# A change to a kernel

A Trainium2 kernel in Tile. Each change is traced through the code before it is run; then its result is given, and at the end why.

## The inputs

From the reference program:

~~~python
D_MODEL = 1024
BATCH = 1
SEQ = 2048
DEPTH = 1
GRID_W = 64
CTX_LEN = 256
N_MIXERS = 3
EPS = 1e-6
D_FF = -(-8 * D_MODEL // (3 * 256)) * 256
D_RNN = (4 * D_MODEL // 3) // 256 * 256
LRU_BLOCK_W = 128
LRU_BLOCKS = D_RNN // LRU_BLOCK_W
LRU_C = 8.0
CONV_W = 4
CONV_LEFT = 2
NA_HEAD_DIM = 64
NA_HEADS = D_MODEL // NA_HEAD_DIM
WIN_ROWS = 8
WIN_COLS = 16
HG_DK = 128
HG_HEADS = D_MODEL // HG_DK
HG_DV = D_MODEL // HG_HEADS
HG_CHUNK = 64
kernel_name = 'hybrid_rglru_natten_hgrn2_prefix_trunk'
_drawn_inputs = setup_inputs
def setup_inputs(seed: int = 0) -> dict:
    key = jax.random.key(seed)
    ks = iter(jax.random.split(key, 32))
    def nrm(shape, scale):
        return scale * jax.random.normal(next(ks), shape, jnp.float32)
    n_a, n_b, n_c = [len(range(kind, DEPTH, N_MIXERS)) for kind in range(N_MIXERS)]
    u = jax.random.uniform(next(ks), (n_a, 2, D_RNN), jnp.float32, 0.9, 0.999)
    s = u ** (1.0 / LRU_C)
    inp = {}
    inp['x'] = nrm((BATCH, SEQ, D_MODEL), 1.0)
    inp['c'] = nrm((BATCH, D_MODEL), 1.0)
    inp['ctx'] = nrm((BATCH, CTX_LEN, D_MODEL), 1.0)
    inp['c_ctx'] = nrm((D_MODEL,), 1.0)
    inp['mod_w'] = nrm((DEPTH, D_MODEL, 6 * D_MODEL), D_MODEL ** -0.5)
    inp['mod_b'] = nrm((DEPTH, 6 * D_MODEL), 0.02)
    inp['norm_mix_g'] = 1.0 + nrm((DEPTH, D_MODEL), 0.02)
    inp['norm_ffn_g'] = 1.0 + nrm((DEPTH, D_MODEL), 0.02)
    inp['ffn_w_gu'] = nrm((DEPTH, D_MODEL, 2 * D_FF), D_MODEL ** -0.5)
    inp['ffn_w_down'] = nrm((DEPTH, D_FF, D_MODEL), D_FF ** -0.5)
    inp['lru_w_in'] = nrm((n_a, D_MODEL, 2 * D_RNN), D_MODEL ** -0.5)
    inp['lru_conv_w'] = nrm((n_a, CONV_W, D_RNN), CONV_W ** -0.5)
    inp['lru_conv_b'] = nrm((n_a, D_RNN), 0.02)
    inp['lru_gate_w'] = nrm((n_a, 2, 2, LRU_BLOCKS, LRU_BLOCK_W, LRU_BLOCK_W), LRU_BLOCK_W ** -0.5)
    inp['lru_gate_b'] = nrm((n_a, 2, 2, D_RNN), 0.02)
    inp['lru_lambda'] = jnp.log(s) - jnp.log1p(-s)
    inp['lru_w_out'] = nrm((n_a, D_RNN, D_MODEL), D_RNN ** -0.5)
    inp['na_w_qkv'] = nrm((n_b, D_MODEL, 3 * D_MODEL), D_MODEL ** -0.5)
    inp['na_q_norm_g'] = 1.0 + nrm((n_b, NA_HEAD_DIM), 0.02)
    inp['na_k_norm_g'] = 1.0 + nrm((n_b, NA_HEAD_DIM), 0.02)
    inp['na_rpb'] = nrm((n_b, NA_HEADS, 2 * WIN_ROWS - 1, 2 * WIN_COLS - 1), 0.05)
    inp['na_w_o'] = nrm((n_b, D_MODEL, D_MODEL), D_MODEL ** -0.5)
    inp['hg_w_in'] = nrm((n_c, D_MODEL, 5 * D_MODEL), D_MODEL ** -0.5)
    inp['hg_lb_logits'] = nrm((DEPTH, D_MODEL), 0.1)
    inp['hg_norm_g'] = 1.0 + nrm((n_c, HG_DV), 0.02)
    inp['hg_w_o'] = nrm((n_c, D_MODEL, D_MODEL), D_MODEL ** -0.5)
    return inp
def setup_inputs(seed=0):
    import zlib
    import numpy as np
    out = dict(_drawn_inputs(seed))
    spreads = {}
    factors = {'ctx': 3.35, 'norm_mix_g': 3.055, 'norm_ffn_g': 8.0, 'lru_gate_b': 8.0}
    for name, (base, spread) in spreads.items():
        noise = np.random.default_rng([zlib.crc32(name.encode()), seed]).standard_normal(out[name].shape)
        drawn = base * np.exp(spread * noise) if base else spread * noise
        out[name] = __import__('jax').numpy.asarray(drawn.astype(out[name].dtype))
    for name, factor in factors.items():
        out[name] = (out[name] * factor).astype(out[name].dtype)
    return out
~~~

## The kernel

This version passes the check below.

~~~python
import concourse.bass as bass
import concourse.tile as tile
from concourse import mybir
from concourse.masks import make_identity
F32 = mybir.dt.float32
F32R = mybir.dt.float32r
I32 = mybir.dt.int32
AF = mybir.ActivationFunctionType
ALU = mybir.AluOpType
PSUM = bass.MemoryType.PSUM
P = 128
D = 1024
KD = D // P
R = 1280
NB = R // P
FF = 2816
NF = FF // P
T = 2048
C = 512
NC_ = T // C
TC = 256
EPS = 1e-6
LRU_C = 8.0
class ByTag:
    def __init__(self, pools, groups):
        self.pool = {t: p for p, g in zip(pools, groups) for t in g}
    def tile(self, shape, dtype, *, tag, **kw):
        return self.pool[tag].tile(shape, dtype, tag=tag, **kw)
class Trunk:
    def __init__(self, tc, io):
        self.tc, self.nc, self.io = tc, tc.nc, io
        self.last_table = None
    def table(self, ins):
        if self.last_table is not None:
            self.tc.add_manual_dep(
                ins.ins, self.last_table,
                mybir.DependencyInfo(mybir.DependencyClass.NoSync, mybir.DependencyReason.DATA),
                reason="order of activation tables")
        self.last_table = ins.ins.name
        return ins
    def act(self, out, in_, func, bias=0.0, scale=1.0):
        return self.table(self.nc.scalar.activation(out, in_, func, bias=bias, scale=scale))
    def split_w(self, raw, name, eng_h=None, eng_l=None):
        nc = self.nc
        n = raw.shape[-1]
        pool, b = (self.wp, 3) if n == 1024 else (self.te, 2)
        h = pool.tile([P, n], F32R, tag=f"wh{n}", name=f"wh_{name}", bufs=b)
        l = pool.tile([P, n], F32R, tag=f"wl{n}", name=f"wl_{name}", bufs=b)
        if eng_h == "v":
            nc.vector.tensor_copy(h, raw)
        else:
            nc.scalar.copy(h, raw)
        (eng_l or nc.vector).tensor_tensor(out=l, in0=raw, in1=h.bitcast(F32), op=ALU.subtract)
        return h, l
    def unit(self, src, name, **kw):
        n = src.shape[-1]
        pool, b = (self.wp, 3) if n == 1024 else (self.te, 1)
        with self.tc.high_priority(offset=self.w_off):
            raw = pool.tile([P, n], F32, tag=f"raw{n}", name=f"raw_{name}", bufs=b)
            self.nc.sync.dma_start(raw, src)
            return self.split_w(raw, name, **kw)
    def mm3(self, ps, w, x, first, last, shared=False):
        mm = self.nc.tensor.matmul
        mm(ps, w[0], x[0], start=first, stop=False, skip_group_check=shared)
        mm(ps, w[0], x[1], start=False, stop=False, skip_group_check=shared)
        mm(ps, w[1], x[0], start=False, stop=last, skip_group_check=shared)
    def bank(self, name, n=C):
        t = self.pp.tile([P, C], F32, tag="ps", name=name, bufs=7)
        return t[:, :n]
    def rstd_of(self, ss, name):
        nc = self.nc
        n = ss.shape[-1]
        sm = lambda s, dt=F32: self.sp.tile([P, n], dt, tag=f"rs_{s}{n}", name=f"{name}_{s}", bufs=2)
        m, y, q, sh = sm("m"), sm("y"), sm("q"), sm("i", I32)
        v = nc.vector
        v.tensor_scalar(out=m, in0=ss, scalar1=1.0 / D, scalar2=EPS, op0=ALU.mult, op1=ALU.add)
        v.tensor_scalar(out=sh, in0=m.bitcast(I32), scalar1=1, scalar2=None, op0=ALU.arith_shift_right)
        v.tensor_scalar(out=y.bitcast(I32), in0=sh, scalar1=-1, scalar2=0x5F3759DF, op0=ALU.mult, op1=ALU.add)
        for _ in range(3):
            v.tensor_tensor(out=q, in0=y, in1=y, op=ALU.mult)
            v.tensor_tensor(out=q, in0=q, in1=m, op=ALU.mult)
            v.tensor_scalar(out=q, in0=q, scalar1=-0.5, scalar2=1.5, op0=ALU.mult, op1=ALU.add)
            v.tensor_tensor(out=y, in0=y, in1=q, op=ALU.mult)
        return y
    def spread(self, y, name):
        nc = self.nc
        n = y.shape[-1]
        diag = self.sp.tile([P, n, P], F32, tag="diag", name=f"{name}_diag", bufs=1)
        nc.vector.tensor_tensor(
            out=diag, in0=self.ident.unsqueeze(1).broadcast_to((P, n, P)),
            in1=y.unsqueeze(2).broadcast_to((P, n, P)), op=ALU.mult)
        ps = self.bank(f"{name}_bc", n * P)
        nc.tensor.matmul(ps, self.ones, diag.rearrange("p n t -> p (n t)"), start=True, stop=True)
        return ps
    def bc_sbuf(self, ps, name):
        n = ps.shape[-1]
        bc = self.sp.tile([P, C], F32, tag="bc", name=f"bc{name}", bufs=2)[:, :n]
        self.nc.scalar.copy(bc, ps)
        return bc
    def constants(self):
        nc, cp, io = self.nc, self.cp, self.io
        self.ident = cp.tile([P, P], F32, name="ident")
        make_identity(nc, self.ident)
        self.ones = cp.tile([P, P], F32, name="ones")
        nc.vector.memset(self.ones, 1.0)
        def load(key, shape):
            t = cp.tile(list(shape), F32, name=f"c_{key}")
            nc.sync.dma_start(t, io[key])
            return t
        cc = load("cc", (P, KD, 2))
        self.mod_b = load("mod_b", (P, 48))
        self.g_mix = load("g_mix", (P, KD))
        self.g_ffn = load("g_ffn", (P, KD))
        self.sc = cp.tile([P, KD, 2], F32, name="silu_c")
        self.act(self.sc, cc, AF.Silu)
        self.mb1 = cp.tile([P, 48], F32, name="mod_b1")
        nc.vector.tensor_scalar_add(self.mb1, self.mod_b, 1.0)
    def constants_rest(self):
        nc, cp, io = self.nc, self.cp, self.io
        def load(key, shape):
            t = cp.tile(list(shape), F32, name=f"c_{key}")
            nc.sync.dma_start(t, io[key])
            return t
        self.conv_w = load("conv_w", (P, NB, 4))
        self.conv_b = load("conv_b", (P, NB))
        self.gate_b = load("gate_b", (P, 2, 2, NB))
        lam = load("lam", (P, 2 * NB))
        v = nc.vector
        t = lambda s: cp.tile([P, 2 * NB], F32, name=f"sp_{s}")
        m, e, z, z2, p = t("m"), t("e"), t("z"), t("z2"), t("p")
        v.tensor_scalar(out=m, in0=lam, scalar1=-1.0, scalar2=0.0, op0=ALU.mult, op1=ALU.max)
        v.tensor_scalar(out=e, in0=lam, scalar1=-1.0, scalar2=None, op0=ALU.mult)
        v.tensor_tensor(out=e, in0=e, in1=lam, op=ALU.min)
        self.act(e, e, AF.Exp)
        v.tensor_scalar_add(z2, e, 2.0)
        v.reciprocal(z2, z2)
        v.tensor_tensor(out=z, in0=e, in1=z2, op=ALU.mult)
        v.tensor_tensor(out=z2, in0=z, in1=z, op=ALU.mult)
        v.memset(p, 2.0 / 17)
        for k in range(15, 0, -2):
            v.tensor_tensor(out=p, in0=p, in1=z2, op=ALU.mult)
            v.tensor_scalar_add(p, p, 2.0 / k)
        v.tensor_tensor(out=p, in0=p, in1=z, op=ALU.mult)
        v.tensor_tensor(out=p, in0=p, in1=m, op=ALU.add)
        self.c_a = cp.tile([P, 2, NB], F32, name="c_a")
        self.c_t = cp.tile([P, 2, NB], F32, name="c_t")
        v.tensor_scalar_mul(self.c_a.rearrange("p d n -> p (d n)"), p, -LRU_C)
        v.tensor_scalar_mul(self.c_t.rearrange("p d n -> p (d n)"), p, 0.5 * LRU_C)
        self.state = cp.tile([P, 2, NB], F32, name="state")
        self.halo = cp.tile([P, NB, 4], F32, name="halo")
        self.edge = cp.tile([P, NB, 3, 2], F32, name="edge")
    def mod_first(self):
        nc = self.nc
        self.A = self.cp.tile([P, KD, 2], F32, name="A_mix")
        self.B = self.cp.tile([P, KD, 2], F32, name="B_mix")
        z = self.wp.tile([P, KD, P], F32, tag="raw1024", name="mod_z", bufs=3)
        nc.gpsimd.memset(z, 0.0)
        st = self.te.tile([P, KD, P], F32R, tag="xtok", name="mod_st", bufs=1)
        nc.vector.tensor_copy(z[:, :, 0:2], self.sc)
        nc.vector.tensor_copy(st, z)
        nc.vector.tensor_tensor(out=st[:, :, 2:4], in0=self.sc, in1=st[:, :, 0:2].bitcast(F32), op=ALU.subtract)
        sel = self.cp.tile([P, 2], F32, name="sel")
        nc.vector.tensor_tensor(out=sel, in0=self.ident[:, 0:2], in1=self.ident[:, 2:4], op=ALU.add)
        self.mod_st, self.sel = st, sel
    def mod_quarter(self, q):
        nc, st, sel = self.nc, self.mod_st, self.sel
        ps = self.bank(f"ps_mod{q}")
        for k in range(KD):
            raw = self.tp.tile([P, C], F32, tag="i", name=f"raw_modf{q}_{k}", bufs=self.ni)
            nc.sync.dma_start(raw, self.io["mod_f"][q, k])
            h = self.te.tile([P, C], F32R, tag="uh", name=f"wh_modf{q}_{k}", bufs=self.nu)
            l = self.te.tile([P, C], F32R, tag="ul", name=f"wl_modf{q}_{k}", bufs=self.nu)
            nc.scalar.copy(h, raw)
            (nc.gpsimd if q and k % 2 else nc.vector).tensor_tensor(out=l, in0=raw, in1=h.bitcast(F32), op=ALU.subtract)
            for w in (h, l):
                nc.tensor.matmul(ps, st[:, k, :], w, start=(k == 0 and w is h), stop=(k == KD - 1 and w is l))
        rows = self.tp.tile([P, C], F32, tag="g", name=f"mod_rows{q}", bufs=2)
        nc.scalar.copy(rows, ps)
        pc = self.pp.tile([P, C], F32, tag="st", name=f"ps_modc{q}", bufs=1)[:, :8].rearrange("p (i s) -> p i s", s=2)
        for i in range(4):
            nc.tensor.matmul(pc[:, i, :], rows[:, i * P : (i + 1) * P], sel,
                             start=(i == 0), stop=(i == 3), skip_group_check=True)
        kb, part = (q // 2) * 4, q % 2
        ks = slice(kb, kb + 4)
        wide = lambda t: t.unsqueeze(2).broadcast_to((P, 4, 2))
        if part == 0:
            nc.vector.tensor_tensor(out=self.B[:, ks, :], in0=pc, in1=wide(self.mod_b[:, ks]), op=ALU.add)
        else:
            nc.vector.tensor_tensor(out=self.A[:, ks, :], in0=pc, in1=wide(self.mb1[:, KD + kb : KD + kb + 4]),
                                    op=ALU.add)
            nc.vector.tensor_tensor(out=self.A[:, ks, :], in0=self.A[:, ks, :], in1=wide(self.g_mix[:, ks]),
                                    op=ALU.mult)
    def mod_rest(self, m):
        nc = self.nc
        if m == 2 * KD:
            self.modv = self.cp.tile([P, 32], F32, name="modv")
        raw = self.wp.tile([P, KD, P], F32, tag="raw1024", name=f"raw_mod{m}", bufs=3)
        nc.sync.dma_start(raw, self.io["mod_w"][m])
        acc = self.te.tile([P, P], F32, tag="macc", name=f"macc{m}", bufs=2)
        nc.vector.tensor_scalar_mul(acc, raw[:, 0, :], self.sc[:, 0, 0:1])
        for kk in range(1, KD):
            nc.vector.scalar_tensor_tensor(out=acc, in0=raw[:, kk, :], scalar=self.sc[:, kk, 0:1],
                                           in1=acc, op0=ALU.mult, op1=ALU.add)
        return lambda: self.mod_rest_sum(m, acc)
    def mod_rest_sum(self, m, acc):
        nc = self.nc
        ps = self.pp.tile([P, C], F32, tag="st", name=f"ps_modr{m}", bufs=1)[:, :1]
        nc.tensor.matmul(ps, acc, self.ones[:, :1], start=True, stop=True)
        j = m - 2 * KD
        nc.vector.tensor_scalar_add(self.modv[:, j : j + 1], ps, self.mod_b[:, m : m + 1])
        if m == 5 * KD - 1:
            self.A2 = self.cp.tile([P, KD], F32, name="A_ffn")
            nc.vector.scalar_tensor_tensor(out=self.A2, in0=self.modv[:, 16:24], scalar=1.0,
                                           in1=self.g_ffn, op0=ALU.add, op1=ALU.mult)
    def norm1_stats(self, seg):
        nc = self.nc
        n = C // P
        ss = self.sp.tile([P, n], F32, tag=f"ss{n}", name=f"ss{seg}", bufs=2)
        for j in range(n):
            t0 = seg * C + j * P
            xt = self.te.tile([P, D], F32, tag="xtok", name=f"xtok{seg}_{j}", bufs=1)
            nc.sync.dma_start(xt, self.io["x"][t0 : t0 + P])
            nc.scalar.activation(xt, xt, AF.Square, accum_out=ss[:, j : j + 1])
        return self.rstd_of(ss, f"rstd{seg}")
    def norm1_first(self, seg):
        nc = self.nc
        n = TC if seg < 0 else C
        src = self.io["ctx_t"] if seg < 0 else self.io["x_t"][seg]
        xs = []
        w = C // n
        for k in range(0, KD, w):
            if seg < 0:
                t = self.te.tile([P, w, n], F32, tag="u", name=f"xc{k}", bufs=self.nu)
            else:
                t = self.tp.tile([P, w, n], F32, tag="r", name=f"x0_{k}", bufs=self.nr)
            nc.sync.dma_start(t, src[:, k : k + w, :])
            xs += [t[:, j, :] for j in range(w)]
        acc = self.tp.tile([P, C], F32, tag="X", name=f"acc{seg}", bufs=2)[:, :n]
        for k in range(KD):
            sq = acc
            if k:
                sq = self.tp.tile([P, C], F32, tag="g", name=f"sq{seg}_{k}", bufs=2)[:, :n]
            nc.scalar.activation(sq, xs[k], AF.Square)
            if k:
                (nc.vector if seg < 0 else nc.gpsimd).tensor_tensor(out=acc, in0=acc, in1=sq, op=ALU.add)
        return acc, xs
    def norm1_sums(self, seg, acc):
        nc = self.nc
        n = acc.shape[-1] // P
        ps = self.bank(f"ss_ps{seg}", n)
        for j in range(n):
            nc.tensor.matmul(ps[:, j : j + 1], acc[:, j * P : (j + 1) * P], self.ones[:, :1],
                             start=(j == 0), stop=(j == n - 1), skip_group_check=True)
        return self.rstd_of(ps, f"rstd{seg}")
    def norm1_apply(self, seg, bc, xs=None, ks=range(KD)):
        nc = self.nc
        s = 1 if seg < 0 else 0
        n = TC if seg < 0 else C
        out = []
        for k in ks:
            if xs is None:
                xr = self.te.tile([P, C], F32, tag="xr", name=f"xr{seg}_{k}", bufs=3)
                nc.sync.dma_start(xr, self.io["x_t"][seg][:, k, :])
            else:
                xr = xs[k]
            nc.vector.scalar_tensor_tensor(out=xr, in0=xr, scalar=self.A[:, k, s : s + 1], in1=bc,
                                           op0=ALU.mult, op1=ALU.mult)
            if seg < 0:
                hl = self.hp.tile([P, 2, TC], F32R, tag="hx", name=f"hc{k}", bufs=self.nh)
                h, l = hl[:, 0, :], hl[:, 1, :]
            else:
                h = self.hp.tile([P, C], F32R, tag="hx", name=f"hh{seg}_{k}", bufs=self.nh)
                l = self.hp.tile([P, C], F32R, tag="hx", name=f"hl{seg}_{k}", bufs=self.nh)
            b = self.B[:, k, s : s + 1]
            nc.scalar.activation(h, xr, AF.Identity, bias=b, scale=1.0)
            nc.vector.scalar_tensor_tensor(out=l, in0=xr, scalar=b, in1=h.bitcast(F32),
                                           op0=ALU.add, op1=ALU.subtract)
            out.append((h, l))
        return out
    def slot(self, tag, seg, n, w, dt=F32):
        if seg >= 0:
            return self.te.tile([P, C + 2], dt, tag=tag, name=f"{tag}{seg}_{n}", bufs=self.nu)[:, :w]
        if n % 2 == 0:
            self.packed[tag] = self.te.tile([P, 2, TC], dt, tag=tag, name=f"{tag}c_{n}", bufs=self.nu)
        return self.packed[tag][:, n % 2]
    def gate_slot(self, tag, seg, n, d, w):
        bufs = dict(r=self.nr, i=self.ni, a=self.na)[tag]
        if seg >= 0:
            return self.tp.tile([P, C + 2], F32, tag=tag, name=f"{tag}{seg}_{n}_{d}", bufs=bufs)[:, :w]
        if d == 0:
            self.packed[tag] = self.tp.tile([P, 2, TC], F32, tag=tag, name=f"{tag}c_{n}", bufs=bufs)
        return self.packed[tag][:, d]
    def u_tiles(self, seg, n, w):
        return (self.slot("u", seg, n, w), self.slot("uh", seg, n, w, F32R), self.slot("ul", seg, n, w, F32R))
    def rec_unit(self, seg, n, w, hx):
        nc = self.nc
        L = TC if seg < 0 else C
        ps = self.bank(f"ps_rec{seg}_{n}", L)
        for k in range(KD):
            ws = slice(k * P, (k + 1) * P)
            self.mm3(ps, (w[0][:, ws], w[1][:, ws]), hx[k], k == 0, k == KD - 1)
        with self.tc.high_priority(offset=150):
            return self.conv(seg, n, ps, L)
    def conv(self, seg, n, ps, L):
        nc = self.nc
        X = self.tp.tile([P, C + 8], F32, tag="X", name=f"X{seg}_{n}", bufs=2)
        if seg <= 0:
            nc.gpsimd.memset(X[:, 0:4], 0.0)
        else:
            nc.gpsimd.tensor_copy(X[:, 0:4], self.halo[:, n, :])
        if seg < 0 or seg == NC_ - 1:
            nc.gpsimd.memset(X[:, 4 + L : 6 + L], 0.0)
        nc.scalar.copy(X[:, 4 : 4 + L], ps)
        if 0 <= seg < NC_ - 1:
            nc.gpsimd.tensor_copy(self.halo[:, n, :], X[:, C : C + 4])
        j0 = 2 if seg <= 0 else 0
        j1 = TC + 2 if seg < 0 else (C + 2 if seg == NC_ - 1 else C)
        w_ = j1 - j0
        u, uh, ul = self.u_tiles(seg, n, w_)
        nc.vector.tensor_scalar(out=u, in0=X[:, j0:j1], scalar1=self.conv_w[:, n, 0:1],
                                scalar2=self.conv_b[:, n : n + 1], op0=ALU.mult, op1=ALU.add)
        for i in range(1, 4):
            nc.vector.scalar_tensor_tensor(out=u, in0=X[:, j0 + i : j1 + i], scalar=self.conv_w[:, n, i : i + 1],
                                           in1=u, op0=ALU.mult, op1=ALU.add)
        nc.vector.tensor_copy(uh, u)
        nc.vector.tensor_tensor(out=ul, in0=u, in1=uh.bitcast(F32), op=ALU.subtract)
        start = 0 if seg <= 0 else seg * C - 2
        return dict(seg=seg, n=n, u=u, uh=uh, ul=ul, w=w_, start=start)
    def gate_unit(self, seg, n, w, hx, direct=False):
        nc = self.nc
        ps = self.bank(f"ps_gate{seg}_{n}")
        for k in range(KD):
            ws = slice(k * P, (k + 1) * P)
            self.mm3(ps, (w[0][:, ws], w[1][:, ws]), hx[k], k == 0, k == KD - 1)
        g = self.tp.tile([P, C], F32, tag="g", name=f"g{seg}_{n}", bufs=2)
        if direct:
            self.act(g, ps, AF.Gelu_apprx_tanh)
            return g
        nc.scalar.copy(g, ps)
        nc.sync.dma_start(self.d_g[n][:, seg * C : (seg + 1) * C], g)
    def z_unit(self, U, gw):
        nc = self.nc
        seg, w, n = U["seg"], U["w"], U["n"]
        U["dirs"] = (0,) if 0 <= seg < NC_ - 1 else (0, 1)
        H = TC + 2
        U["r"], U["i"] = [], []
        for d in range(2):
            r = self.gate_slot("r", seg, n, d, w)
            i = self.gate_slot("i", seg, n, d, w)
            U["r"].append(r)
            U["i"].append(i)
            both = self.bank(f"ps_z{seg}_{n}_{d}t") if w > C else None
            for q, dst in ((1, i), (0, r)):
                ws = slice((2 * d + q) * P, (2 * d + q + 1) * P)
                wg = (gw[0][:, ws], gw[1][:, ws])
                for a, b in [(0, w)] if w <= C else [(0, H), (H, w)]:
                    if a == 0:
                        ps = self.bank(f"ps_z{seg}_{n}_{d}{q}", b - a)
                        self.mm3(ps, wg, (U["uh"][:, a:b], U["ul"][:, a:b]), True, True)
                    else:
                        ps = both[:, (1 - q) * TC : (2 - q) * TC]
                        self.mm3(ps, wg, (U["uh"][:, a:b], U["ul"][:, a:b]), q == 1, q == 0, shared=True)
                    self.act(dst[:, a:b], ps, AF.Sigmoid, bias=self.gate_b[:, d, q, n : n + 1])
            nc.gpsimd.tensor_tensor(out=i, in0=i, in1=U["u"], op=ALU.mult)
            s0 = U["start"]
            if d not in U["dirs"]:
                nc.sync.dma_start(self.d_ab[n][:, 0, s0 : s0 + w], r)
                nc.sync.dma_start(self.d_ab[n][:, 1, s0 : s0 + w], i)
            elif d == 1 and seg == NC_ - 1:
                nc.gpsimd.tensor_copy(self.edge[:, n, 0, :], r[:, 0:2])
                nc.gpsimd.tensor_copy(self.edge[:, n, 1, :], i[:, 0:2])
    def a_tables(self, units):
        for U in units:
            n = U["n"]
            U["a"] = []
            for d in U["dirs"]:
                a, r = self.gate_slot("a", U["seg"], n, d, U["w"]), U["r"][d]
                U["a"].append(a)
                self.act(a, r, AF.Exp, scale=self.c_a[:, d, n : n + 1])
                self.act(r, r, AF.Tanh, scale=self.c_t[:, d, n : n + 1])
        for U in units:
            for d in U["dirs"]:
                self.act(U["r"][d], U["r"][d], AF.Sqrt)
    def a_unit(self, U):
        nc = self.nc
        seg, n, w, s0 = U["seg"], U["n"], U["w"], U["start"]
        for d in U["dirs"]:
            a, r, i = U["a"][d], U["r"][d], U["i"][d]
            nc.vector.scalar_tensor_tensor(out=r, in0=a, scalar=1.0, in1=r, op0=ALU.add, op1=ALU.mult)
            nc.vector.tensor_tensor(out=r, in0=r, in1=i, op=ALU.mult)
            step = 1 - 2 * d
            nc.vector.tensor_tensor_scan(out=i[:, ::step], data0=a[:, ::step], data1=r[:, ::step],
                                         initial=0.0 if seg < 0 else self.state[:, d, n : n + 1],
                                         op0=ALU.mult, op1=ALU.add)
        h, hb = U["i"]
        if seg < NC_ - 1:
            nc.gpsimd.tensor_copy(self.state[:, 0, n : n + 1], h[:, w - 1 : w])
        if seg < 0:
            nc.gpsimd.tensor_copy(self.state[:, 1, n : n + 1], hb[:, 0:1])
        elif seg == NC_ - 1:
            nc.gpsimd.tensor_copy(self.edge[:, n, 2, :], h[:, 0:2])
            nc.gpsimd.tensor_copy(self.state[:, 1, n : n + 1], hb[:, 2:3])
            nc.vector.tensor_tensor(out=hb[:, 2:], in0=hb[:, 2:], in1=h[:, 2:], op=ALU.add)
            if n < NB - 4:
                nc.sync.dma_start(self.d_rec[n], hb[:, 2:])
            else:
                self.rec[n] = hb[:, 2:]
        else:
            nc.sync.dma_start(self.d_hf[n][:, s0 : s0 + w], h)
    def sweep1(self):
        nc, io = self.nc, self.io
        self.nu, self.nr, self.ni, self.na, self.nh = 5, 9, 9, 6, 24
        self.d_g = [self.dp.tile([P, T], F32, name=f"d_g{n}") for n in range(NB)]
        self.d_hf = [self.dp.tile([P, T], F32, name=f"d_hf{n}") for n in range(NB)]
        self.d_ab = [self.dp.tile([P, 2, T], F32, name=f"d_ab{n}") for n in range(NB)]
        self.d_rec = [self.dp.tile([P, C], F32, name=f"d_rec{n}") for n in range(NB)]
        self.d_rg = [self.dp.tile([P, NB, C], F32, name=f"d_rg{c}") for c in range(NC_)]
        self.d_x1 = [self.dp.tile([P, KD, C], F32, name=f"d_x1{c}") for c in range(NC_)]
        self.packed, self.rec = {}, {}
        self.constants()
        self.mod_first()
        acc, xs = {}, {}
        acc[-1], xs[-1] = self.norm1_first(-1)
        acc[0], xs[0] = self.norm1_first(0)
        self.mod_quarter(0)
        y = {s: self.norm1_sums(s, acc[s]) for s in (-1, 0)}
        self.mod_quarter(1)
        bc = {s: self.bc_sbuf(self.spread(y[s], f"n1_{s}"), f"n1_{s}") for s in (-1, 0)}
        low, high = range(KD // 2), range(KD // 2, KD)
        jobs = []
        ends = {}
        for p in range(NC_):
            sizes = [5, 5] if 0 < p < NC_ - 1 else [3, 3, 2, 2]
            ends[p] = [sum(sizes[: i + 1]) - 1 for i in range(len(sizes))]
            if p < NC_ - 1:
                for n in range(NB):
                    jobs.append(("rec", p, n))
                    if n:
                        jobs += [("gate", p, n - 1), ("z", p, n - 1)]
                jobs += [("gate", p, NB - 1), ("z", p, NB - 1)]
            else:
                jobs += [("rec", p, 0), ("rec", p, 1)]
                gates = iter(range(NB))
                gate = lambda: jobs.append(("gate", p, next(gates)))
                for n in range(2, NB):
                    jobs.append(("rec", p, n))
                    if n % 2:
                        gate()
                    jobs.append(("z", p, n - 2))
                gate()
                gate()
                jobs += [("z", p, NB - 2), ("z", p, NB - 1)]
                for n in gates:
                    jobs.append(("gate", p, n))
        work = [j for j in jobs if j[0] != "z"]
        W, ahead = {}, 0
        def fetch(upto):
            nonlocal ahead
            while ahead < len(work) and ahead <= upto:
                k, p, n = work[ahead]
                W[work[ahead]] = self.unit(io["w_rec" if k == "rec" else "w_gate"][n], f"{k}{p}_{n}",
                                           eng_h="v", eng_l=nc.gpsimd)
                ahead += 1
        self.w_off = 0
        fetch(1)
        self.mod_quarter(2)
        self.mod_quarter(3)
        hx = {s: self.norm1_apply(s, bc[s], xs[s], low) for s in (-1, 0)}
        for s in (-1, 0):
            hx[s] += self.norm1_apply(s, bc[s], xs[s], high)
        self.constants_rest()
        rest = list(range(2 * KD, 5 * KD))
        spans = (range(2, 9), range(1, 7), range(1, 7), range(0, 5))
        pend, sums = [], []
        y = None
        for job in jobs:
            kind, p, n = job
            self.w_off = 0 if job == jobs[0] else 200
            if kind != "z":
                fetch(work.index(job) + 2)
            if kind == "rec":
                w = W.pop(job)
                for s in ([-1, 0] if p == 0 else [p]):
                    pend.append(self.rec_unit(s, n, w, hx[s]))
                if p < NC_ - 1 and n == 5:
                    y = self.norm1_stats(p + 1)
                if p < NC_ - 1 and n == 8 + (p == 0):
                    b = self.bc_sbuf(self.spread(y, f"n1_{p + 1}"), f"n1_{p + 1}")
                    hx[p + 1] = self.norm1_apply(p + 1, b)
                for f in sums:
                    f()
                sums = []
                if n in spans[p]:
                    sums.append(self.mod_rest(rest.pop(0)))
            elif kind == "gate":
                direct = p == NC_ - 1 and n >= NB - 4
                g = self.gate_unit(p, n, W.pop(job), hx[p], direct)
                if direct:
                    self.rg_last(n, g)
            else:
                gw = self.unit(io["gate_w"][n], f"gw{p}_{n}", eng_h="v", eng_l=nc.gpsimd)
                units = [U for U in pend if (max(U["seg"], 0), U["n"]) == (p, n)]
                for U in units:
                    self.z_unit(U, gw)
                if n in ends[p]:
                    units = [U for U in pend if (max(U["seg"], 0), U["n"]) <= (p, n)]
                    pend = [U for U in pend if (max(U["seg"], 0), U["n"]) > (p, n)]
                    self.a_tables(units)
                    for U in units:
                        self.a_unit(U)
                if p == NC_ - 1 and n >= NB - 2:
                    for n2 in range(4) if n == NB - 2 else range(4, NB - 4):
                        g = self.te.tile([P, C + 2], F32, tag="u", name=f"g3_{n2}", bufs=self.nu)[:, :C]
                        nc.sync.dma_start(g, self.d_g[n2][:, (NC_ - 1) * C :])
                        self.act(g, g, AF.Gelu_apprx_tanh)
                        self.rg_last(n2, g)
    def temp(self, tags, key, name, two=False):
        tag, bufs = tags[key]
        return self.tp.tile([P, 2, C] if two else [P, C], F32, tag=tag, name=name, bufs=bufs)
    def back_load(self, c, n, tags):
        nc = self.nc
        end = C - 2 if c == NC_ - 2 else C
        cs = slice(c * C, c * C + end)
        t = {k: self.temp(tags, "ld", f"{k}{c}_{n}") for k in ("br", "bi", "bh", "bg")}
        srcs = (self.d_ab[n][:, 0], self.d_ab[n][:, 1], self.d_hf[n])
        for j, (k, src) in enumerate(zip(("br", "bi", "bh"), srcs)):
            nc.sync.dma_start(t[k][:, :end], src[:, cs])
            if end < C:
                nc.vector.tensor_copy(t[k][:, end:], self.edge[:, n, j, :])
        nc.sync.dma_start(t["bg"], self.d_g[n][:, c * C : (c + 1) * C])
        t["ba"] = self.temp(tags, "ld", f"ba{c}_{n}")
        return t
    def back(self, c, units, tags):
        nc = self.nc
        for n, t in units:
            self.act(t["bg"], t["bg"], AF.Gelu_apprx_tanh)
        for n, t in units:
            self.act(t["ba"], t["br"], AF.Exp, scale=self.c_a[:, 1, n : n + 1])
            self.act(t["br"], t["br"], AF.Tanh, scale=self.c_t[:, 1, n : n + 1])
        for n, t in units:
            self.act(t["br"], t["br"], AF.Sqrt)
        for n, t in units:
            a, r, i, hf, g = (t[k] for k in ("ba", "br", "bi", "bh", "bg"))
            nc.vector.scalar_tensor_tensor(out=r, in0=a, scalar=1.0, in1=r, op0=ALU.add, op1=ALU.mult)
            nc.vector.tensor_tensor(out=r, in0=r, in1=i, op=ALU.mult)
            st = self.state[:, 1, n : n + 1]
            nc.vector.tensor_tensor_scan(out=i[:, ::-1], data0=a[:, ::-1], data1=r[:, ::-1],
                                         initial=st, op0=ALU.mult, op1=ALU.add)
            if c > 0:
                nc.vector.tensor_copy(st, i[:, 0:1])
            nc.vector.tensor_tensor(out=hf, in0=hf, in1=i, op=ALU.add)
            nc.vector.tensor_tensor(out=hf, in0=hf, in1=g, op=ALU.mult)
            nc.sync.dma_start(self.d_rg[c][:, n, :], hf)
    def rg_last(self, n, g):
        nc = self.nc
        t = self.rec.get(n)
        if t is None:
            t = self.te.tile([P, C], F32, tag="xr", name=f"rec_{n}", bufs=3)
            nc.sync.dma_start(t, self.d_rec[n])
        nc.vector.tensor_tensor(out=g, in0=t, in1=g, op=ALU.mult)
        nc.sync.dma_start(self.d_rg[NC_ - 1][:, n, :], g)
    def rg_parts(self, c, tags):
        nc = self.nc
        rg = []
        for n in range(NB):
            raw = self.temp(tags, "rgr", f"rgr{c}_{n}")
            nc.sync.dma_start(raw, self.d_rg[c][:, n, :])
            if c == NC_ - 1:
                h, l = (self.ap_.tile([P, C], F32R, tag="act", name=f"rg{s}{c}_{n}", bufs=44) for s in "hl")
            else:
                h, l = (self.hp.tile([P, C], F32R, tag="h2", name=f"rg{s}{c}_{n}", bufs=20) for s in "hl")
            nc.scalar.copy(h, raw)
            nc.vector.tensor_tensor(out=l, in0=raw, in1=h.bitcast(F32), op=ALU.subtract)
            rg.append((h, l))
        return rg
    def x1_of(self, c, d, ps, ts, acc, tags):
        nc = self.nc
        n = ts.stop - ts.start
        x1 = self.temp(tags, "x1", f"x1_{c}_{d}_{ts.start}")[:, :n]
        nc.sync.dma_start(x1, self.io["x_t"][c][:, d, ts])
        nc.vector.scalar_tensor_tensor(out=x1, in0=ps, scalar=self.modv[:, d : d + 1], in1=x1,
                                       op0=ALU.mult, op1=ALU.add)
        nc.sync.dma_start(self.d_x1[c][:, d, ts], x1)
        self.square_sum(c, d, x1, acc, tags)
    def square_sum(self, c, d, x1, acc, tags):
        nc = self.nc
        n = x1.shape[-1]
        if d == 0:
            nc.scalar.activation(acc, x1, AF.Square)
        else:
            sq = self.temp(tags, "sq", f"sq{c}_{d}")[:, :n]
            nc.scalar.activation(sq, x1, AF.Square)
            nc.vector.tensor_tensor(out=acc, in0=acc, in1=sq, op=ALU.add)
    def bc_of(self, c, acc, name):
        nc = self.nc
        n = acc.shape[-1] // P
        ps = self.pp.tile([P, C], F32, tag="st", name=f"ss_ps{name}", bufs=1)[:, :n]
        for j in range(n):
            nc.tensor.matmul(ps[:, j : j + 1], acc[:, j * P : (j + 1) * P], self.ones[:, :1],
                             start=(j == 0), stop=(j == n - 1), skip_group_check=True)
        y = self.rstd_of(ps, f"rstd2_{name}")
        bps = self.spread(y, f"n2_{name}")
        return self.bc_sbuf(bps, name)
    def w_out(self, c, rg, tags):
        acc = self.temp(tags, "acc", f"acc{c}")
        for dg in range(2):
            ps = [self.bank(f"ps_wo{c}_{dg}{i}") for i in range(4)]
            for np_ in range(NB // 2):
                w = self.unit(self.io["w_out"][dg, np_], f"wo{c}_{dg}{np_}")
                for i in range(4):
                    for j in range(2):
                        n = 2 * np_ + j
                        ws = slice(j * C + i * P, j * C + (i + 1) * P)
                        self.mm3(ps[i], (w[0][:, ws], w[1][:, ws]), rg[n], n == 0, n == NB - 1)
            for i in range(4):
                self.x1_of(c, 4 * dg + i, ps[i], slice(0, C), acc, tags)
        return acc
    def w_out_halves(self, c, rg, tags, beside):
        nc = self.nc
        H = C // 2
        both = self.temp(tags, "acc", f"acc{c}")
        for t in range(2):
            ts = slice(t * H, (t + 1) * H)
            acc = both[:, ts]
            ps = [self.bank(f"ps_wo{c}_{t}{i}") for i in range(4)]
            for np_ in range(NB // 2):
                ws2 = [self.unit(self.io["w_out"][dg, np_], f"wo{c}_{t}{dg}{np_}") for dg in range(2)]
                for d in range(KD):
                    for j in range(2):
                        n = 2 * np_ + j
                        w = ws2[d // 4]
                        ws = slice(j * C + (d % 4) * P, j * C + (d % 4 + 1) * P)
                        self.mm3(ps[d // 2][:, (d % 2) * H : (d % 2 + 1) * H], (w[0][:, ws], w[1][:, ws]),
                                 (rg[n][0][:, ts], rg[n][1][:, ts]), n == 0 and d % 2 == 0,
                                 n == NB - 1 and d % 2 == 1, shared=True)
                beside(t, np_)
            for i in range(KD // 2):
                two = self.temp(tags, "x1", f"x1_{c}_{i}_{t}")[:, :].rearrange("p (d t) -> p d t", d=2)
                nc.sync.dma_start(two, self.io["x_t"][c][:, 2 * i : 2 * i + 2, ts])
                for e in range(2):
                    d, x1 = 2 * i + e, two[:, e, :]
                    nc.vector.scalar_tensor_tensor(out=x1, in0=ps[i][:, e * H : (e + 1) * H],
                                                   scalar=self.modv[:, d : d + 1], in1=x1,
                                                   op0=ALU.mult, op1=ALU.add)
                    self.square_sum(c, d, x1, acc, tags)
                nc.sync.dma_start(self.d_x1[c][:, 2 * i : 2 * i + 2, ts], two)
            yield acc
    def norm2(self, c, k, h, l, ts, bc):
        nc = self.nc
        n = ts.stop - ts.start
        x1 = self.tp.tile([P, C], F32, tag="x1", name=f"x1n_{c}_{k}_{ts.start}", bufs=self.nx)[:, :n]
        nc.sync.dma_start(x1, self.d_x1[c][:, k, ts])
        nc.vector.scalar_tensor_tensor(out=x1, in0=x1, scalar=self.A2[:, k : k + 1], in1=bc,
                                       op0=ALU.mult, op1=ALU.mult)
        b = self.modv[:, 8 + k : 9 + k]
        nc.scalar.activation(h[:, ts], x1, AF.Identity, bias=b, scale=1.0)
        nc.vector.scalar_tensor_tensor(out=l[:, ts], in0=x1, scalar=b, in1=h[:, ts].bitcast(F32),
                                       op0=ALU.add, op1=ALU.subtract)
    def h2_tiles(self, c, k):
        return tuple(self.hp.tile([P, C], F32R, tag="h2", name=f"h2{s}{c}_{k}", bufs=20) for s in "hl")
    def up_mm(self, c, f, ab, ps, h2, t=None):
        w = self.unit(self.io["gu"][f, ab], f"gu{c}_{f}_{ab}_{t}")
        ts = slice(0, C) if t is None else slice(t * C // 2, (t + 1) * C // 2)
        for k in range(KD):
            ws = slice(k * P, (k + 1) * P)
            self.mm3(ps[:, ts], (w[0][:, ws], w[1][:, ws]), (h2[k][0][:, ts], h2[k][1][:, ts]),
                     k == 0 and t != 1, k == KD - 1 and t != 0, shared=t is not None)
    def up_act(self, c, f, ps):
        nc = self.nc
        s = self.tp.tile([P, C], F32, tag="silu", name=f"silu{c}_{f}", bufs=2)
        self.act(s, ps[0], AF.Silu)
        nc.vector.tensor_tensor(out=s, in0=ps[1], in1=s, op=ALU.mult)
        h = self.ap_.tile([P, C], F32R, tag="act", name=f"ah{c}_{f}", bufs=44)
        l = self.ap_.tile([P, C], F32R, tag="act", name=f"al{c}_{f}", bufs=44)
        nc.scalar.copy(h, s)
        nc.vector.tensor_tensor(out=l, in0=s, in1=h.bitcast(F32), op=ALU.subtract)
        return h, l
    def ffn_up(self, c, h2, after, second_half=None):
        out, split = [], 0
        if second_half:
            split = 3
            ps = [[self.bank(f"ps_gu{c}_{f}_{ab}") for ab in range(2)] for f in range(split)]
            for t in range(2):
                for f in range(split):
                    for ab in range(2):
                        self.up_mm(c, f, ab, ps[f][ab], h2, t)
                    if (t, f) == (0, 1):
                        second_half()
            out = [self.up_act(c, f, ps[f]) for f in range(split)]
        for f in range(split, NF):
            ps = [self.bank(f"ps_gu{c}_{f}_{ab}") for ab in range(2)]
            for ab in range(2):
                self.up_mm(c, f, ab, ps[ab], h2)
            out.append(self.up_act(c, f, ps))
            after(f)
        return out
    def ffn_down(self, c, a, after=None):
        nc, io = self.nc, self.io
        for dg in range(2):
            ps = [self.bank(f"ps_dn{c}_{dg}{i}") for i in range(4)]
            for fp in range(NF // 2):
                w = self.unit(io["down"][dg, fp], f"dn{c}_{dg}{fp}")
                for i in range(4):
                    for j in range(2):
                        f = 2 * fp + j
                        ws = slice(j * C + i * P, j * C + (i + 1) * P)
                        self.mm3(ps[i], (w[0][:, ws], w[1][:, ws]), a[f], f == 0, f == NF - 1)
                if after:
                    after(dg, fp)
            for i in range(4):
                d = 4 * dg + i
                x1 = self.tp.tile([P, C], F32, tag="x1", name=f"x1o_{c}_{d}", bufs=self.nx)
                nc.sync.dma_start(x1, self.d_x1[c][:, d, :])
                nc.vector.scalar_tensor_tensor(out=x1, in0=ps[i], scalar=self.modv[:, 24 + d : 25 + d], in1=x1,
                                               op0=ALU.mult, op1=ALU.add)
                nc.sync.dma_start(io["out"][c][:, d, :], x1)
    def sweep2(self):
        self.nx = 3
        T2 = dict(ld=("ld", 10), rgr=("ld", 10), x1=("x1", self.nx), sq=("silu", 2),
                  acc=("acc", 1))
        top = NC_ - 1
        sums, loads = [], {}
        h2 = [self.h2_tiles(top, k) for k in range(KD)]
        H = C // 2
        half = []
        def beside_out(t, np_):
            if t == 1 and np_ == 1:
                half.append(self.bc_of(top, half[0], f"{top}_0"))
            if t == 1 and np_ >= 2:
                for k in range(3 * (np_ - 2), min(3 * (np_ - 1), KD)):
                    self.norm2(top, k, *h2[k], slice(0, H), half[1])
        for acc in self.w_out_halves(top, self.rg_parts(top, T2), T2, beside_out):
            half.append(acc)
        acc1 = half[-1]
        def second_half():
            bc1 = self.bc_of(top, acc1, f"{top}_1")
            for k in range(KD):
                self.norm2(top, k, *h2[k], slice(H, C), bc1)
        for c in range(top, -1, -1):
            def beside_up(f, c=c):
                for g in sums:
                    g()
                sums.clear()
                if c == top and 12 <= f < 12 + KD:
                    sums.append(self.mod_rest(5 * KD + f - 12))
                if c == top:
                    for n in range(NB):
                        if f == 4 + n * 9 // 5:
                            self.back(c - 1, [(n, loads.pop(n))], T2)
                        if f == 3 + n * 9 // 5:
                            loads[n] = self.back_load(c - 1, n, T2)
            a = self.ffn_up(c, h2, beside_up, second_half if c == top else None)
            if c > 0:
                acc = self.w_out(c - 1, self.rg_parts(c - 1, T2), T2)
                h2, bc = [], []
            def beside_down(dg, fp, c=c):
                if c > 1:
                    s = dg * (NF // 2) + fp
                    for m in range(5):
                        if s == 4 * m + 3:
                            self.back(c - 2, [(n, loads.pop(n)) for n in (2 * m, 2 * m + 1)], T2)
                        if s == 4 * m + 1:
                            for n in (2 * m, 2 * m + 1):
                                loads[n] = self.back_load(c - 2, n, T2)
                if c > 0 and dg == 0 and fp == 2:
                    bc.append(self.bc_of(c - 1, acc, f"{c - 1}"))
                if c > 0 and dg == 0 and 3 <= fp < 3 + KD:
                    k = fp - 3
                    h2.append(self.h2_tiles(c - 1, k))
                    self.norm2(c - 1, k, *h2[k], slice(0, C), bc[0])
            self.ffn_down(c, a, beside_down)
    def run(self):
        tc = self.tc
        with (
            tc.tile_pool(name="cp", bufs=1) as self.cp,
            tc.tile_pool(name="sp", bufs=2) as self.sp,
            tc.tile_pool(name="dp", bufs=1, space=bass.MemoryType.DRAM) as self.dp,
            tc.tile_pool(name="pp", bufs=1, space=PSUM) as self.pp,
            tc.tile_pool(name="wp", bufs=3) as self.wp,
        ):
            with (
                tc.tile_pool(name="s1a", bufs=1) as pa,
                tc.tile_pool(name="s1b", bufs=1) as pb,
                tc.tile_pool(name="s1c", bufs=1) as pc,
                tc.tile_pool(name="s1d", bufs=1) as pd,
            ):
                groups = (("raw512", "wh512", "wl512", "macc", "xtok", "uh", "ul", "X", "u"), ("hx",), ("r", "a"),
                          ("i", "xr", "g"))
                self.te = self.tp = self.hp = ByTag((pa, pb, pc, pd), groups)
                self.sweep1()
            with (
                tc.tile_pool(name="t2", bufs=1, reuse_waits="tile") as self.tp,
                tc.tile_pool(name="act", bufs=1, reuse_waits="tile") as self.ap_,
                tc.tile_pool(name="h2", bufs=1, reuse_waits="tile") as self.hp,
            ):
                self.te = self.tp
                self.sweep2()
def kernel(**inputs):
    import numpy as np
    import concourse.bacc as _bacc
    from concourse.bass_utils import run_bass_kernel_spmd as _run
    v = {k: np.asarray(a) for k, a in inputs.items()}
    x = v["x"][0]
    cols = lambda a: a.reshape(-1, P).T
    tm = lambda a, n: a.reshape(-1, n, KD, P).transpose(0, 3, 2, 1)
    wcol = lambda a: a.reshape(KD, P, -1, P).transpose(2, 1, 0, 3).reshape(-1, P, KD * P)
    w_in = v["lru_w_in"][0]
    gu = v["ffn_w_gu"][0]
    def wrow(a):
        m = a.shape[0] // P
        return a.reshape(m // 2, 2, P, 2, C).transpose(3, 0, 2, 1, 4).reshape(2, m // 2, P, 2 * C)
    arrays = {
        "x": x,
        "ctx": v["ctx"][0],
        "x_t": tm(x, C),
        "ctx_t": tm(v["ctx"][0], TC)[0],
        "cc": np.stack([cols(v["c"][0]), cols(v["c_ctx"])], axis=2),
        "mod_f": v["mod_w"][0][:, : 2 * D].reshape(KD, P, 2, 2, C).transpose(3, 2, 0, 1, 4).reshape(4, KD, P, C),
        "mod_w": wcol(v["mod_w"][0]).reshape(48, P, KD, P),
        "mod_b": cols(v["mod_b"][0]),
        "g_mix": cols(v["norm_mix_g"][0]),
        "g_ffn": cols(v["norm_ffn_g"][0]),
        "w_gate": wcol(w_in[:, :R]),
        "w_rec": wcol(w_in[:, R:]),
        "gate_w": v["lru_gate_w"][0].transpose(2, 3, 0, 1, 4).reshape(NB, P, 4 * P),
        "conv_w": v["lru_conv_w"][0].reshape(4, NB, P).transpose(2, 1, 0),
        "conv_b": cols(v["lru_conv_b"][0]),
        "gate_b": v["lru_gate_b"][0].reshape(2, 2, NB, P).transpose(3, 0, 1, 2),
        "lam": cols(v["lru_lambda"][0].reshape(-1)),
        "w_out": wrow(v["lru_w_out"][0]),
        "gu": np.stack([wcol(gu[:, :FF]), wcol(gu[:, FF:])], axis=1),
        "down": wrow(v["ffn_w_down"][0]),
    }
    arrays = {k: np.ascontiguousarray(a) for k, a in arrays.items()}
    nc = _bacc.Bacc("TRN2", target_bir_lowering=False, num_devices=1)
    io = {k: nc.dram_tensor(f"in_{k}", a.shape, F32, kind="ExternalInput").ap() for k, a in arrays.items()}
    io["out"] = nc.dram_tensor("out_t", (NC_, P, KD, C), F32, kind="ExternalOutput").ap()
    with tile.TileContext(nc, schedule_with_timeline_sim=True) as tc:
        Trunk(tc, io).run()
    r = _run(nc, [{f"in_{k}": a for k, a in arrays.items()}], core_ids=[0])
    out = r.results[0]["out_t"]
    return np.ascontiguousarray(out.transpose(0, 3, 2, 1).reshape(1, T, D))
~~~

## The check

Each version is built for the chip and then run in the instruction-level simulator with its race detector on. The run must end, and the outputs must be finite and agree with the reference within bounds. A version can fail by a data race, a semaphore race, a deadlock, NaN or inf, wrong values, a read of memory that it has not written, or a refusal by the build. The simulator fills memory that was never written with NaN and refuses most reads of bytes that still belong to an earlier tile. Tile gives a tile its slot at its first write; tiles of one tag take their slots in the order in which the code first writes them, while other ready work may be reordered; a deadlock over slots is found when the kernel is built.

## Change 1, to the kernel above

~~~diff
--- before.py
+++ after.py
@@ -350,6 +350,7 @@
             U["r"].append(r)
             U["i"].append(i)
             both = self.bank(f"ps_z{seg}_{n}_{d}t") if w > C else None
+            parts = []
             for q, dst in ((1, i), (0, r)):
                 ws = slice((2 * d + q) * P, (2 * d + q + 1) * P)
                 wg = (gw[0][:, ws], gw[1][:, ws])
@@ -360,7 +361,9 @@
                     else:
                         ps = both[:, (1 - q) * TC : (2 - q) * TC]
                         self.mm3(ps, wg, (U["uh"][:, a:b], U["ul"][:, a:b]), q == 1, q == 0, shared=True)
-                    self.act(dst[:, a:b], ps, AF.Sigmoid, bias=self.gate_b[:, d, q, n : n + 1])
+                    parts.append((dst[:, a:b], ps, q))
+            for dst, ps, q in parts:
+                self.act(dst, ps, AF.Sigmoid, bias=self.gate_b[:, d, q, n : n + 1])
             nc.gpsimd.tensor_tensor(out=i, in0=i, in1=U["u"], op=ALU.mult)
             s0 = U["start"]
             if d not in U["dirs"]:
@@ -447,8 +450,8 @@
                     if n % 2:
                         gate()
                     jobs.append(("z", p, n - 2))
-                gate()
-                gate()
+                for _ in range(3):
+                    gate()
                 jobs += [("z", p, NB - 2), ("z", p, NB - 1)]
                 for n in gates:
                     jobs.append(("gate", p, n))
@@ -508,8 +511,8 @@
                     self.a_tables(units)
                     for U in units:
                         self.a_unit(U)
-                if p == NC_ - 1 and n >= NB - 2:
-                    for n2 in range(4) if n == NB - 2 else range(4, NB - 4):
+                if p == NC_ - 1 and n in (7, 9):
+                    for n2 in range(5) if n == 7 else range(5, NB - 4):
                         g = self.te.tile([P, C + 2], F32, tag="u", name=f"g3_{n2}", bufs=self.nu)[:, :C]
                         nc.sync.dma_start(g, self.d_g[n2][:, (NC_ - 1) * C :])
                         self.act(g, g, AF.Gelu_apprx_tanh)
~~~

### Trace

1. The hunks, in order.
 - Hunk 1 (`z_unit`): adds a list `parts` for each `d`. The (destination, PSUM view, `q`) triples are collected there.
 - Hunk 2 (`z_unit`): the Sigmoid moves out of the `q` loop into a loop over `parts`. It touches tag "ps" (7 banks), tags "r" and "i", and `gate_b`.
 - Hunk 3 (`sweep1`, job list for p = 3): after the `rec` loop, three gates are queued instead of two, ahead of z 8 and z 9. It touches `gates`, `d_g`, tag "g" and `rg_last`.
 - Hunk 4 (`sweep1`, end of the z branch): the late Gelu loop runs at z 7 with n2 in 0..4 and at z 9 with n2 in 5..5. Before, it ran at z 8 with 0..3 and at z 9 with 4..5. It touches tag "u" (5 slots), `d_g`, `d_rec` and `d_rg[3]`.

2. Hunks 1 and 2, operands. Does the deferred loop see the right values? Each tuple holds `dst[:, a:b]`, `ps` and `q` as they were when appended. The second loop rebinds `dst`, `ps` and `q`, and the lines after it use `i`, `r`, `d` and `w`, none of which is rebound. The bias is `self.gate_b[:, d, q, n : n + 1]` with the stored `q`. The Sigmoid of `i` still precedes that of `r`, so the activation-table chain keeps its order.

3. Hunks 1 and 2, PSUM. For segments -1, 0, 1 and 2 the widths are 256, 510, 512 and 512, so `both` is None and two banks per `d` wait for their Sigmoids. For segment 3, w = 514 with H = 258. The pieces are (0, 258) in a bank of their own and (258, 514), 256 columns wide, in `both`.
 Is `both` spoilt by the missing read in between? q = 1 goes first with `start=True` into columns 0:256. q = 0 follows with `start=False` into 256:512. On trn2, `first_mm` clears the bits of the whole bank, so q = 0's first matmul finds clear bits and overwrites, and its next two add. The columns are disjoint, and the Trainium skill's page "PSUM — Partial Sum Buffer" permits this form.
 Three banks are held until four Sigmoids have run, out of seven. Those Sigmoids wait only on matmuls already issued for this `d`, so no bank waits on itself.

4. Hunk 3, the job list for p = 3, run by hand.
 - Start: rec 0, rec 1.
 - n = 2: rec 2, z 0.
 - n = 3: rec 3, gate 0, z 1.
 - n = 4: rec 4, z 2.
 - n = 5: rec 5, gate 1, z 3.
 - n = 6: rec 6, z 4.
 - n = 7: rec 7, gate 2, z 5.
 - n = 8: rec 8, z 6.
 - n = 9: rec 9, gate 3, z 7.
 - Then gate 4, gate 5, gate 6, z 8, z 9, gate 7, gate 8, gate 9.
 `work` is built from this same list, so the weight prefetch follows the new order.

5. Gate 6 is direct, since `n >= NB - 4` means n >= 6. Does `rg_last(6, g)` find its recurrence? `ends[3]` is [2, 5, 7, 9], so z 7 flushes units 6 and 7. `a_unit` there runs `self.rec[n] = hb[:, 2:]` for both. Gate 6 comes after z 7, so `self.rec.get(6)` returns a tile already traced. Its g is stored to `d_rg[3][:, 6, :]` by `rg_last`. The late loops never name n2 = 6, so nothing needs `d_g[6]` for this segment.

6. Hunk 4 at z 7: who wrote the bytes that are read? The read is `nc.sync.dma_start(g, self.d_g[n2][:, (NC_ - 1) * C :])`, columns 1536 to 2047 of `d_g[n2]`. The only writer of those columns is `gate_unit(3, n2)`, through `nc.sync.dma_start(self.d_g[n][:, seg * C : (seg + 1) * C], g)` with seg = 3.
 By step 4, gates 0, 1, 2 and 3 precede z 7, which covers n2 = 0..3. n2 = 4 needs gate 4, which is the next job after z 7.
 Passes 0, 1 and 2 wrote columns 0..511, 512..1023 and 1024..1535 of `d_g[4]`, none of the 512 columns read. `d_g` is made fresh in `sweep1` as a DRAM tile, one buffer per name, and no input is copied into it.

7. Could scheduling put gate 4's store before that load? Dependencies are tracked in trace order. The load of `d_g[4]` is traced before the store to the same columns, so the store is a write after a read and is held behind it. It is an ordered pair, hence no data race; the order is simply the wrong way round. Every schedule that keeps the dependencies loads 128 × 512 fp32 values never written, filled with NaN. Were that load let through, the Gelu would take them, `rg_last(4, g)` would multiply them by `d_rec[4]`, and `d_rg[3][:, 4, :]` would carry NaN into `rg_parts(3, ...)` and the output projection.

8. The other recurrence operands at z 7: `d_rec[0..2]` are stored at the flush of z 2 and `d_rec[3..5]` at the flush of z 5. At z 9, n2 = 5 needs `d_g[5]`, written by gate 5 ahead of z 8. Only n2 = 4 is out of place.

9. Hunk 4, slots of tag "u". At z 7 the tiles u8 and u9 are already written (rec 8 and rec 9 precede it) and are still to be read by z 8 and z 9. That leaves three slots of five for the five tiles `g3_0`..`g3_4`. Does `g3_3` need u8's slot? If slots went round strictly in turn after u5, u6 and u7, it would: u8 is released by z 8's product `i * u`, which needs z 8's Sigmoid, and that is chained behind the Gelu of `g3_3`. That would be a cycle at build.
 Allocation is from a pool of free slots, however. `g3_0` is released after its store to `d_rg[3]`, which waits on nothing of z 8, so `g3_3` and `g3_4` can take the slots of `g3_0` and `g3_1`. On that allocation the cycle does not form; it remains a lesser possibility.

10. Weighing. The load of `d_g[4][:, 1536:2048]` ahead of its only writer follows from the job list alone and occurs on every schedule. The slot cycle depends on an allocation policy that the free pool speaks against. NaN in the outputs would be the consequence of the unwritten read, which comes first. The forecast is a failure by reading memory never written.

Verdict before the run: it reads memory that it has not written, or goes out of bounds (chance of passing: 3 in 100).

### Result

The version produced NaN or inf.

~~~text
NonfiniteError: d_g4_85 has 65536 nan elements, 100%
~~~

## Trying a fix

Steps 6 and 7 found this: `d_g4_85` is `d_g[4]`, and its 65536 NaN elements are 128 × 512 from columns 1536:2048. The z 7 range must stop at 4, leaving n2 = 4 for z 9; moving gate 4 would disturb the job list.

~~~diff
--- before.py
+++ after.py
@@ -513,5 +513,5 @@
                         self.a_unit(U)
                 if p == NC_ - 1 and n in (7, 9):
-                    for n2 in range(5) if n == 7 else range(5, NB - 4):
+                    for n2 in range(4) if n == 7 else range(4, NB - 4):
                         g = self.te.tile([P, C + 2], F32, tag="u", name=f"g3_{n2}", bufs=self.nu)[:, :C]
                         nc.sync.dma_start(g, self.d_g[n2][:, (NC_ - 1) * C :])
~~~

Gates 0 to 3 precede z 7 and gates 4 and 5 precede z 9, so every late load follows its store, and n2 still covers 0..5 once. The z 7 loop now takes four "u" tiles with u8 and u9 live; five got through the build, so a slot cycle is unlikely. The `rec` tiles of 6 and 7 exist before their gates. What is left is a second fault hidden by the NaN, such as in the deferred Sigmoids, which the trace clears. Chance of passing: 94 in 100.

The patched version passed the check.

The run confirms that loading n2 = 4 at z 9 cures the fault; the patched version was not run on a chip. It gives up one part of the change: the fifth late Gelu at z 7, now back at z 9. By the traced order, calling the late loop after gate 4 would have kept all five together. The deferred Sigmoids and the third early gate passed only in combination, so neither is proven alone.

## Why change 1 failed

The rule comes from the code and the simulator's NaN fill: the gate's store must be traced before the load of the same columns, because dependency tracking keeps the traced order.

Before the change, the late loop loaded n2 = 0..3 at z 8 and 4, 5 at z 9, after gates 4 and 5.

On a chip the load would also precede its store, so Gelu would take whatever the buffer held: harm.

The trace in hindsight. Steps 4, 6 and 7 decided it, and they hold on the order of the load and the store. The checker reports the unwritten read as NaN in the buffer; step 10 expected the unwritten read to be met first and the NaN after it. Step 10's mechanism holds, but its forecast class was wrong: the result is NaN or inf, and not a read of memory never written.

Step 9 left a slot cycle on tag "u" open. The message comes from running data, so the build found no cycle with five `g3` tiles at z 7. The patched version takes four there while u8 and u9 await z 8 and z 9, and it passed. Step 3 is wrong to say that the Sigmoids wait only on matmuls of this `d`: `table` also chains them behind the earlier activations, and their outputs need slots of "r" and "i". Its conclusion and step 2 stand, and the patched version, which keeps the deferred Sigmoids, was built and passed.

To carry over. When a consumer loop over a DRAM scratch is moved or its range widened, list the job order and check for every index that the store of the columns read is traced before the load. Dependency tracking keeps a wrong trace order instead of correcting it.
